# A change to a kernel

A Trainium2 kernel in raw Bass. Each change is traced through the code before it is run; then its result is given, and at the end why.

## The inputs

From the reference program:

~~~python
D_MODEL = 1024
BATCH = 1
SEQ = 512
DEPTH = 2
GRID_W = 64
CTX_LEN = 256
N_EVEN = (DEPTH + 1) // 2
N_ODD = DEPTH // 2
EPS = 1e-6
ML_HEADS = 4
ML_DK = 64
ML_DV = 128
ML_CHUNK = 64
SC_WIDTH = D_MODEL // 2
CONV_K = 3
HYB_SIZES = (ML_HEADS * ML_DK, ML_HEADS * ML_DK, ML_HEADS * ML_DV, ML_HEADS * ML_DV, 4 * ML_HEADS, SC_WIDTH, SC_WIDTH, SC_WIDTH)
HYB_IN = sum(HYB_SIZES)
HYB_OUT = ML_HEADS * ML_DV + SC_WIDTH
ATT_HEADS = 16
KV_HEADS = 4
HEAD_DIM = 64
ATT_IN = (ATT_HEADS + 2 * KV_HEADS) * HEAD_DIM
Q_BLOCK = 128
ROPE_THETA = 10000.0
MLP_HIDDEN = 4 * D_MODEL
DEPTH_2 = 1
CHUNK = 64
N_MEM = 256
SB_HEADS = 8
SB_HEAD_DIM = 64
SB_WIDTH = SB_HEADS * SB_HEAD_DIM
SB_BLOCK = 128
CONV_CH = 256
CONV_WIDTH = 31
SSM_CH = 256
SSM_GROUP = 16
SSM_GROUPS = SSM_CH // SSM_GROUP
SSM_STATE = 64
MIX_WIDTH = SB_WIDTH + CONV_CH + SSM_CH
IN_PROJ = 3 * SB_WIDTH + 2 * CONV_CH + SSM_CH
XA_HEADS = 4
XA_HEAD_DIM = D_MODEL // XA_HEADS
XA_WIDTH = XA_HEADS * XA_HEAD_DIM
def setup_inputs(seed=0):
    out = dict(first_inputs(seed))
    for name, value in second_inputs(seed + 1).items():
        if name != "x":
            out[name + "_2"] = value
    return out
def setup_inputs(seed=0):
    import zlib
    import numpy as np
    out = dict(_drawn_inputs(seed))
    spreads = {}
    factors = {'mlstm_norm_g': 6.261,
     'q_norm_g': 8.0,
     'k_norm_g': 8.0,
     'norm_mix_g_2': 6.666,
     'sb_q_norm_g_2': 8.0,
     'sb_k_norm_g_2': 8.0,
     'conv_dw_b_2': 7.826,
     'conv_ln_g_2': 8.0,
     'conv_ln_b_2': 8.0,
     'ssm_lam_re_2': 8.0,
     'ssm_lam_im_2': 3.111,
     'ssm_log_dt_2': 4.075,
     'ssm_b_re_2': 4.426,
     'ssm_b_im_2': 4.128,
     'ssm_c_re_2': 4.698,
     'ssm_c_im_2': 4.089,
     'branch_norm_g_2': 7.237,
     'norm_xa_g_2': 8.0,
     'norm_mem_g_2': 8.0,
     'xa_q_norm_g_2': 8.0,
     'xa_k_norm_g_2': 8.0,
     'norm_ffn_g_2': 8.0}
    for name, (base, spread) in spreads.items():
        noise = np.random.default_rng([zlib.crc32(name.encode()), seed]).standard_normal(out[name].shape)
        drawn = base * np.exp(spread * noise) if base else spread * noise
        out[name] = __import__('jax').numpy.asarray(drawn.astype(out[name].dtype))
    for name, factor in factors.items():
        out[name] = (out[name] * factor).astype(out[name].dtype)
    return out
~~~

## The kernel

This version passes the check below. Parts that the changes do not touch are left out, as marked.

~~~python
from contextlib import ExitStack
import numpy as np
import concourse.bass as bass
from concourse import mybir
F32 = mybir.dt.float32
F32R = mybir.dt.float32r
ALU = mybir.AluOpType
ACT = mybir.ActivationFunctionType
AX = mybir.AxisListType
P = 128
D = 1024
KC = D // P
NCTX = 256
NX = 512
NT = NCTX + NX
# ... lines 16 to 28 left out
TILE = KC * P
# ... lines 30 to 36 left out
C_ONE, C_ID, C_BLK, C_MF, C_MB, C_TRI, C_NEG, C_MS = range(8)
# ... lines 38 to 46 left out
PC = column_numbers([("ada_b", 96), ("n1g", 16), ("n2g", 16), ("conv_w", 12), ("mn_g", 4), ("gate_b", 4),
# ... lines 48 to 69 left out
def first(kind, nth=0):
# ... lines 71 to 80 left out
def block_program(nc, wstream, adastream, xin, mem, cvec, pcols, consts, ropes, ssm, small, out):
    stack = ExitStack()
    with stack:
        sems = {}
        def S(name):
            if name not in sems:
                sems[name] = stack.enter_context(nc.semaphore(name))
            return sems[name]
        base = nc.sbuf_base + (-nc.sbuf_base) % 64
        at = [base]
        def sb(name, shape, dt=F32, offset=None):
            size = 4 * int(np.prod(shape[1:]))
            if offset is None:
                offset = at[0]
                at[0] += size + (-size) % 32
            assert offset + size <= nc.sbuf_usable_end, (name, offset, size)
            return nc.alloc_sbuf_tensor_at(name, shape, dt, offset=offset)
        X = sb("X", [P, KC, NT])
# ... lines 99 to 110 left out
        MOD = sb("MOD", [P, 2, ADA_CHUNKS, 2])
# ... lines 112 to 114 left out
        AT = sb("AT", [P, KC, 2])
# ... lines 116 to 119 left out
        arena = at[0]
        HID = sb("HID", [P, HID_CHUNKS, 2, NT], F32R)
        T1 = sb("T1", [P, 2, NT])
        T2 = sb("T2", [P, 2, NT])
        ACC = sb("ACC", [P, NT])
        RS = sb("RS", [P, NT])
        SQ = T1
# ... lines 127 to 138 left out
        PS = nc.alloc_psum_tensor("PS", [P, 8, 512], F32)
        def const(i, rows=P, cols=P):
            return CST[0:rows, i, 0:cols]
        def pc(col, n=1, rows=P):
            return PCT[0:rows, col:col + n]
        def H(k):
            return (HA if k < 4 else HB)[:, k % 4]
        def bank(slot, r):
            return PS[:, 2 * slot, 0:NCTX] if r == "c" else PS[:, 2 * slot + 1, 0:NX]
# ... lines 148 to 153 left out
        def of_norm(n, step, value):
            order = ["0a", "0b", "1a", "1b", "2a", "2b", "2c"]
            if step in ("sq", "acc"):
                order.insert(3, "2m")
            elif step in ("scaled", "hi", "lo"):
                order.insert(4, "2m")
            def count(x):
                if step == "acc" and x not in ("0a", "2m"):
# ... lines 162 to 167 stand in the diff
            lo, hi = span(regions)
            return range(lo // P, hi // P)
        per = {"T": 16, "A": 8, "V": 8}
        freed_by = {"A": [0], "V": [0]}
        for _, who in PLAN:
            who = "V" if who == "W" else who
            for e in "AV":
                freed_by[e].append(freed_by[e][-1] + (e == who))
# ... lines 176 to 191 left out
        at_ = [arena + 71936]
# ... lines 193 to 206 left out
        REC = tiny("REC", [P, 2, ML_HEADS])
# ... lines 208 to 283 left out
        CH = sb("CH", [P, 2, NX + 32], offset=arena + 49152)
# ... lines 285 to 304 left out
        RSG = sb("RSG", [P, 3, NX], offset=arena + 61440)
        XQ = sb("XQ", [P, KC, NX], offset=arena + 16384)
        SQ3 = sb("SQ3", [P, 2, NX], offset=arena + 32768)
        HR3 = sb("HR3", [P, 2, NX], offset=arena + 36864)
        HT3 = sb("HT3", [P, 2, NX], offset=arena + 40960)
# ... lines 310 to 315 stand in the diff
            return PRM[:, i, :] if c is None else PRM[:, i, c:c + 1]
        MIX_ORDER = [4, 5, 0, 1, 2, 3, 6, 7]
        MIX_GROUP = [0, 0, 1, 1, 1, 1, 2, 2]
        MIX_FIRST = [1, 0, 1, 0, 0, 0, 1, 0]
# ... lines 320 to 335 left out
        HEADS3 = Head("hq", [(1 + 2 * h, [(XQ[:, 2 * h + i, :], PC["xqg"] + i) for i in range(2)], NX, C_ONE, 256)
# ... lines 337 to 342 left out
        def sb_bank(a, i, lo, hi=NX):
# ... lines 344 to 369 left out
        def _(sp):
            def load(dst, src, name):
                sp.dma_start(dst, src).then_inc(S(name), 16)
# ... lines 373 to 447 left out
            sp.wait_ge(S("tile_done"), T_OUT2)
# ... lines 449 to 490 left out
            pool.wait_ge(S("tile_done"), 25)
# ... lines 492 to 593 left out
            pool.wait_ge(S("tile_done"), T_OUT2)
# ... lines 595 to 606 left out
        def _(pe):
            seen = {}
# ... lines 609 to 648 left out
                mm.then_inc(S("tile_done"), 1)
            def gemm_pair(t, regions, src, q=0, nk=KC, ready=None, order=None):
                pe.wait_ge(S("w_lo"), q * per["T"] + t + 2)
                banks_free(t, q)
                order = order or list(range(nk))
                for k in order:
                    ready(k)
                    a = src(k)
                    for tt in (t, t + 1):
                        if k == order[0] and tt > t:
                            banks_free(tt, q)
                        for wp, ap in ((0, 0), (0, 1), (1, 0)):
                            for bk, lo, hi in parts(tt % 2, regions):
                                mm = pe.matmul(PS[:, bk, 0:hi - lo], HL[:, tt % RING, wp, k * P:(k + 1) * P], a[:, ap, lo:hi],
                                               start=(k == order[0] and (wp, ap) == (0, 0)),
                                               stop=(k == order[-1] and (wp, ap) == (1, 0)))
                        if k == order[-1]:
                            mm.then_inc(S("tile_done"), 1)
            def gemm_wide(t0, n, width, blocks, banks, ready=None):
                banks_free(t0, 0, wide=True)
                per = TILE // width
                for j in range(n):
# ... lines 671 to 678 left out
                    mm.then_inc(S("tile_done"), 1)
# ... lines 680 to 685 left out
            def gemm_banks(t0, n, blocks, banks, other=0, between=None):
                width, per = 512, TILE // 512
# ... lines 688 to 691 left out
                for j in range(n):
# ... lines 693 to 708 left out
                    mm.then_inc(S("tile_done"), 1)
# ... lines 710 to 712 left out
            def norm_sum(n, regions, squares=None):
                squares = squares or regions
                blocks, last = blocks_of(regions), blocks_of(squares)
                pe.wait_ge(S("norm_acc"), of_norm(n, "acc", KC - (n != "0a")))
                for b in blocks:
                    mm = pe.matmul(PS[:, 5, b:b + 1], ACC[:, b * P:(b + 1) * P], const(C_ONE)[:, 0:1], start=(b == blocks[0]),
                              stop=True, skip_group_check=(b != blocks[0]))
                if n != "0a":
                    keep_clock(2 if len(blocks) > 4 else 1)
                    pe.wait_ge(S("norm_sq"), of_norm(n, "sq", KC))
                for b in last if n != "0a" else ():
                    mm = pe.matmul(PS[:, 5, b:b + 1], SQ[:, (KC - 1) % 2, b * P:(b + 1) * P], const(C_ONE)[:, 0:1],
                                   start=False, stop=True, skip_group_check=True)
                mm.then_inc(S("norm_sum"), 1)
            def norm_spread(n, regions):
                if n != "0a":
                    keep_clock(2)
                pe.wait_ge(S("norm_root"), of_norm(n, "root", 1))
                for b in blocks_of(regions):
                    bk, o = (5, b) if b < NCTX // P else (6, b - NCTX // P)
                    mm = pe.matmul(PS[:, bk, o * P:(o + 1) * P], RS[:, b:b + 1].to_broadcast([P, P]), const(C_ID),
                                   start=True, stop=True)
# ... lines 735 to 740 stand in the diff
                        pe.wait_ge(S("norm_lo"), of_norm(n, "lo", k + 1))
                        seen[n] = k + 1
                return ready
            def mlp(layer, t0, regions):
                nid = f"{layer}b"
                def quarter(q, t):
                    gemm_pair(t, regions, H, ready=lambda k: pe.wait_ge(S("norm_lo"), of_norm(nid, "lo", k + 1)))
                    for j in range(2, 8):
                        gemm(t + j, regions, H)
                    for j in range(8):
                        def ready(k):
                            if j == 0:
                                pe.wait_ge(S("hid_ready"), q * 8 + 32 * layer + k + 1)
# ... lines 754 to 759 left out
            def key_turns():
                pe.wait_ge(S("free_A"), freed_by["A"][4])
# ... lines 762 to 780 left out
            def mlstm():
# ... lines 782 to 809 left out
                def sums(n):
                    d, b = ML_STEPS[n]
                    pe.wait_ge(S("masked"), n + 1)
                    if n:
                        pe.wait_ge(S("num_read"), n)
                    if n >= 2:
                        pe.wait_ge(S("state_new"), states_until(n - 1))
                    for c in range(2):
                        dst = PS[:, 4 + c, 0:2 * (ML_DV + 1)]
                        if n >= 2:
                            pe.matmul(dst, QW[:, n % 2, c, :], STATE[d][:, c, :], start=True, stop=True)
                        for i in range(2):
                            o = slice(i * (ML_DV + 1), (i + 1) * (ML_DV + 1))
                            mm = pe.matmul(dst[:, o], DT[:, n % 2, 2 * c + i, :], V1[:, b, 2 * c + i, :], start=(n < 2),
                                           stop=True, skip_group_check=(n >= 2))
                    mm.then_inc(S("summed"), 1)
                    if WITH_STATE[n]:
                        pe.wait_ge(S("k_weighted"), states_until(n + 1))
                        if n:
                            pe.wait_ge(S("state_new"), states_until(n))
                        for c in range(2):
                            pair = slice(2 * c, 2 * c + 2)
                            mm = pe.matmul(PS[:, STATE_BANK[c], 0:2 * (ML_DV + 1)],
                                           KW[:, n % 2, pair, :].rearrange("p h n -> p (h n)"),
                                           V1[:, b, pair, :].rearrange("p h n -> p (h n)"), start=True, stop=True)
                        mm.then_inc(S("state_sums"), 1)
# ... lines 836 to 873 left out
            ready = norm_ready("0a")
# ... lines 875 to 889 left out
            ready = None
# ... lines 891 to 1008 left out
            ready = norm_ready("2a")
# ... lines 1010 to 1095 left out
            def logits(c):
# ... lines 1097 to 1103 left out
                for n, (a, i) in enumerate(SB_LOGITS):
# ... lines 1105 to 1109 left out
                    mm = pe.matmul(sb_bank(a, i, lo), KS[p, c, lo:lo + P], QS[p, c, lo:NX], start=(n < 6), stop=True,
                                   skip_group_check=True)
                    if n < 2:
                        mm.then_inc(S("sb_first"), 1)
                for a, i in SB_MASKS:
                    pe.matmul(sb_bank(a, i, i * P, (i + 1) * P), const(C_ID), const(C_MS), start=False, stop=True,
                              skip_group_check=True).then_inc(S("sb_logits"), 1)
# ... lines 1117 to 1180 left out
                    mix_sum(6)
                    mix_sum(7)
                pe.wait_ge(S("mix_lo"), MIX_ORDER.index(m) + 1)
            gemm_pair(t, "x", H, ready=mix_ready, order=MIX_ORDER)
# ... lines 1185 to 1193 stand in the diff
                elif 2 <= i < 8:
                    gemm(t + i, "x", H)
                for j, job in enumerate(HEADS3.jobs):
                    if job[0] == i - 1:
                        head_sums(HEADS3, j)
# ... lines 1199 to 1231 left out
                    xa_turn(n - 2)
                if n >= 6 and n % 4 == 2:
                    xa_values((n - 6) // 4)
            gemm_pair(t, "x", H, ready=lambda k: pe.wait_ge(S("xa_low"), k + 1))
# ... lines 1236 to 1245 stand in the diff
                    def ready(k):
                        if j == 0:
                            pe.wait_ge(S("hid_ready"), 64 + before + k + 1)
                    gemm(t + 2 * n + j, "x", lambda k: HID[:, k], nk=n, ready=ready)
# ... lines 1250 to 1252 left out
        def _(act):
            def high(t, q=0):
                if isinstance(q, int) and q * per["T"] + t >= LAST_TILE:
                    return
                act.wait_ge(S(f"w_in{t % RAW_RING}"), q * (per["T"] * 16 // RAW_RING) + 16 * (t // RAW_RING + 1))
                if t >= RING or not isinstance(q, int):
                    act.wait_ge(S("tile_done"), q * per["T"] + t - RING + 1)
                act.activation(HL[:, t % RING, 0, :], RAW[:, t % RAW_RING, :], ACT.Copy).then_inc(S("w_hi"), 1)
            def tile(t, q=0):
                high(t + AHEAD, q)
                act.wait_ge(S("tile_done"), q * per["T"] + t + 1)
            def evac(t, regions, dst, func=ACT.Copy, scale=1.0, sem="free_A"):
# ... lines 1265 to 1268 left out
            def square(n, k, lo, hi, sem, value):
                act.wait_ge(S(sem), value)
                if k >= 2:
                    act.wait_ge(S("norm_acc"), of_norm(n, "acc", k - 1))
                act.activation(SQ[:, k % 2, lo:hi], X[:, k, lo:hi], ACT.Square).then_inc(S("norm_sq"), 1)
# ... lines 1274 to 1277 left out
            def norm_root(n, regions):
                act.wait_ge(S("norm_sum"), of_norm(n, "sum", 1))
                blocks = blocks_of(regions)
                r = RS[:, blocks[0]:blocks[-1] + 1]
                rsqrt([(r, PS[:, 5, blocks[0]:blocks[-1] + 1])], D, "norm_rsqrt")
                act.wait_ge(S("norm_rsqrt"), of_norm(n, "rsqrt", 1))
                act.activation(r, r, ACT.Exp, scale=-0.5).then_inc(S("norm_rsqrt"), 1)
            def norm_high(n, k, regions, bias):
                act.wait_ge(S("norm_scaled"), of_norm(n, "scaled", k + 1))
                for r in regions:
                    lo, hi = REG[r]
                    b = bias(k, "xc".index(r)) if bias else None
                    f = dict(bias=b) if bias else {}
                    a = act.activation(H(k)[:, 0, lo:hi], norm_buffer(k)[:, lo:hi], ACT.Identity if bias else ACT.Copy, **f)
                a.then_inc(S("norm_hi"), 1)
            def norm(n, regions, bias, between=None):
                for k in range(KC):
# ... lines 1295 to 1300 stand in the diff
                        tile(t0 + j, q)
                        if j >= 2:
                            act.wait_ge(S("hid_ready"), q * 8 + 32 * layer + j - 1)
                        for bk, lo, hi in parts((t0 + j) % 2, regions):
                            a = act.activation(T1[:, j % 2, lo:hi], PS[:, bk, 0:hi - lo], ACT.Relu)
                        a.then_inc(S("free_A"), 1)
                        act.wait_ge(S("free_A"), q * 8 + freed_by["A"][t0 + j] + 1)
                        lo, hi = span(regions)
                        act.activation(HID[:, j, 0, lo:hi], T1[:, j % 2, lo:hi], ACT.Square).then_inc(S("hid_hi"), 1)
# ... lines 1310 to 1322 left out
            act.activation(prm(R_DT), pc(PC["ldt"], KC), ACT.Exp).then_inc(S("prm_act"), 1)
            act.wait_ge(S("prm_dve"), 1)
            act.activation(prm(R_MAG), prm(R_T0), ACT.Exp).then_inc(S("prm_act"), 1)
            act.wait_ge(S("prm_dve"), 2)
            act.activation(prm(R_SIN), prm(R_T1), ACT.Sin)
            act.activation(prm(R_T2), prm(R_T1), ACT.Sin, scale=0.5).then_inc(S("prm_act"), 1)
# ... lines 1329 to 1331 left out
            act.activation(CVE[:, :, :], CV[:, :, :], ACT.Exp, scale=-1.0).then_inc(S("c_exp"), 1)
# ... lines 1333 to 1335 left out
            act.activation(CB[:, :, :], PS[:, 0:4, :].rearrange("p (v b) n -> p v (b n)", v=2),
                           ACT.Copy).then_inc(S("c_rows_read"), 1)
            norm_root("0a", "cx")
            for g in range(3):
# ... lines 1340 to 1342 left out
                act.activation(ROW[:, g * P:(g + 1) * P], PS[:, ROW_BANK[g], 0:P], ACT.Copy).then_inc(S("act_once"), 1)
# ... lines 1344 to 1355 left out
            for i in range(4):
# ... lines 1357 to 1361 left out
                if i == 0:
                    act.wait_ge(S("gate_rows"), 1)
                    act.activation(RB[:, :], RB[:, :], ACT.Exp, scale=-1.0).then_inc(S("gate_exp"), 1)
# ... lines 1365 to 1375 left out
                            act.wait_ge(S("tile_done"), t)
# ... lines 1377 to 1422 left out
            def first_half(n):
                d, b = ML_STEPS[n]
                act.wait_ge(S("inverse"), n + 1)
                for h in range(ML_HEADS):
                    a = act.activation(HS[:, b, h, :], numerators()[:, h // 2, h % 2, 0:ML_DV], ACT.Copy,
                                       scale=REC[:, n % 2, h:h + 1])
# ... lines 1429 to 1449 left out
            act.wait_ge(S("tile_done"), 25)
# ... lines 1451 to 1511 left out
            def head_high(j):
                act.wait_ge(S("hn_ready"), j + 1)
                act.activation(HSPLIT[j][0], HJOBS[j][2], ACT.Copy).then_inc(S("hn_high"), 1)
            for i in range(1, SLOTS + 2):
                if i < SLOTS:
                    tile(t)
                    for j, (slot, r, dst, g, _) in enumerate(HJOBS):
                        if slot != i:
                            continue
                        src = bank(t % 2, r)
# ... lines 1522 to 1526 left out
                    act.wait_ge(S("hn_square"), sum(x[0] <= i for x in HJOBS))
                    act.sem_inc(S("free_A"), 1)
# ... lines 1529 to 1541 left out
            def att_exp(g):
# ... lines 1543 to 1546 left out
                act.activation(full, halves(PS[:, 4 + g % 2, :]), ACT.Exp, scale=HEAD_DIM ** -0.5).then_inc(S("att_exp"), 1)
                act.wait_ge(S("att_exp"), g + 1)
                act.activation(high, full, ACT.Copy).then_inc(S("att_ph"), 1)
            def att_high(c):
                act.wait_ge(S("att_out"), 2 * c + 2)
                act.activation(H(c)[:, 0, NCTX:NT], RC[:, :], ACT.Copy).then_inc(S("att_high"), 1)
# ... lines 1553 to 1562 left out
            for i in range(8):
                tile(t)
                square("1b", i, NCTX, NT, "x_new", of_norm("1a", "x_new", i + 1))
                t += 1
            norm_root("1b", "cx")
            norm("1b", "x", shift((1, 3)))
            mlp(1, t, "x", "2a")
            t += 64
            def head_evac(hd, t, s, reg="x"):
                j = max(i for i in range(len(hd.jobs)) if hd.first_square[i] <= s)
                _, parts, n, _, _ = hd.jobs[j]
                dst, g = parts[s - hd.first_square[j]]
                tile(t)
# ... lines 1576 to 1583 stand in the diff
                _, _, n, _, dim = hd.jobs[j]
                act.wait_ge(S(hd.name + "_sum"), j + 1)
                if j >= 2:
                    act.wait_ge(S(hd.name + "_scaled"), j - 1)
                rsqrt([(hd.hr[:, j % 2, 0:n], PS[:, 5 + 2 * (j % 2), 0:n])], dim, hd.name + "_rsqrt")
                act.wait_ge(S(hd.name + "_rsqrt"), (3 if hd is HEADS2 else 2) * j + 1)
                act.activation(hd.hr[:, j % 2, 0:n], hd.hr[:, j % 2, 0:n], ACT.Exp,
                               scale=-0.5).then_inc(S(hd.name + "_rsqrt"), 1)
                if hd is HEADS2:
                    act.wait_ge(S(hd.name + "_rsqrt"), 3 * j + 2)
                    act.activation(hd.ht[:, j % 2, 0:n], hd.hr[:, j % 2, 0:n], ACT.Square).then_inc(S(hd.name + "_rsqrt"), 1)
            norm_root("2a", "x")
            norm("2a", "x", None)
            for i in range(2):
                tile(t)
                act.activation(UU[:, i, :].rearrange("p (i j) -> p i j", i=4),
                               bank(t % 2, "x").rearrange("p (j i) -> p i j", i=4), ACT.Copy).then_inc(S("free_A"), 1)
                t += 1
            for i in range(2):
                tile(t)
                act.activation(HT2[:, i, :], bank(t % 2, "x"), ACT.Exp, scale=-1.0).then_inc(S("free_A"), 1)
# ... lines 1605 to 1608 left out
            for i in range(17):
# ... lines 1610 to 1613 left out
                else:
# ... lines 1615 to 1617 left out
                    for b in range(4):
                        if b < 3:
                            act.wait_ge(S("bank_done"), 6 + b)
                        else:
                            act.wait_ge(S("tile_done"), t)
# ... lines 1623 to 1639 left out
            act.activation(HT2[:, 0, :], HT2[:, 0, :], ACT.Exp, scale=-0.5).then_inc(S("cv_rsqrt"), 1)
# ... lines 1641 to 1651 left out
            for g in range(4):
                act.wait_ge(S("bt_done"), g + 1)
                act.activation(BT[:, g // 2, 4 * (g % 2):4 * (g % 2) + 4, :],
                               PS[:, 4 + g % 2, :].rearrange("p (c n) -> p c n", n=P), ACT.Copy).then_inc(S("bt_ready"), 1)
# ... lines 1656 to 1659 left out
            def sb_ln(c, a):
                act.wait_ge(S("sb_abs"), 2 * c + a + 1)
                act.activation(AB[:, a], AB[:, a], ACT.Exp, scale=-1.0).then_inc(S("sb_ln"), 1)
                act.wait_ge(S("sb_ln"), 4 * c + 2 * a + 1)
                act.activation(AB[:, a], AB[:, a], ACT.Ln, bias=1.0).then_inc(S("sb_ln"), 1)
            def sb_weights(c, a):
                for i in (3, 2, 1, 0):
                    act.wait_ge(S("sb_args"), 8 * c + 4 * a + 4 - i)
                    act.activation(WT[a][:, sb_part(i)], sb_bank(a, i, i * P), ACT.Exp).then_inc(S("sb_weights"), 1)
            def state_copy(g):
                act.wait_ge(S("y_done"), g + 1)
                act.activation(X[:, 2 * g:2 * g + 2, 0:NCTX], PS[:, 7, :].rearrange("p (a n) -> p a n", n=NCTX),
                               ACT.Copy).then_inc(S("y_out"), 1)
            act.wait_ge(S("hm_scaled"), len(HEADS2.jobs))
            act.wait_ge(S("cv_act"), 1)
            for c in range(SB_PAIRS):
                for n in range(6):
                    a = sb_abs(c, n)
                a.then_inc(S("sb_abs"), 1)
                sb_ln(c, 0)
                for n in range(6, 8):
                    a = sb_abs(c, n)
                a.then_inc(S("sb_abs"), 1)
# ... lines 1683 to 1695 stand in the diff
                if c < AHEAD:
                    high(t + c)
            def mix_square(k):
                if k == 0:
# ... lines 1700 to 1706 left out
                act.activation(SQM[:, k % 2, :], mix_source(k), ACT.Square).then_inc(S("mix_square"), 1)
            def mix_root(g):
# ... lines 1709 to 1712 left out
                act.activation(RSG[:, g, :], RSG[:, g, :], ACT.Exp, scale=-0.5).then_inc(S("mix_rsqrt"), 1)
                act.wait_ge(S("mix_rsqrt"), 3 * g + 2)
                act.activation(NTM[:, g, :], RSG[:, g, :], ACT.Square).then_inc(S("mix_rsqrt"), 1)
            def mix_high(k):
                act.wait_ge(S("mix_scaled"), k + 1)
                act.activation(H(MIX_ORDER[k])[:, 0, NCTX:NT], TB[:, k % 4, :], ACT.Copy).then_inc(S("mix_hi"), 1)
            def gate(c):
                act.wait_ge(S("clamped"), CLAMPS + c + 1)
                act.activation(GT[:, c, :], GT[:, c, :], ACT.Exp, scale=-1.0).then_inc(S("glu_exp"), 1)
# ... lines 1722 to 1724 left out
                act.activation(GR[:, c, :], GR[:, c, :], ACT.Exp, scale=-1.0).then_inc(S("glu_exp"), 1)
# ... lines 1726 to 1740 left out
            mix_high(5)
            mix_square(7)
            mix_root(2)
            mix_high(6)
# ... lines 1745 to 1754 stand in the diff
                    t += 1
                for j, job in enumerate(HEADS3.jobs[:-1]):
                    if job[0] == i - 1:
                        heads_rsqrt(HEADS3, j)
            def xa_turned(n):
# ... lines 1760 to 1763 left out
                act.activation(XT[:, h % 2, :, b * P:(b + 1) * P], PS[:, 2 + n % 2, 0:NCTX].rearrange("p (k q) -> p k q", k=2),
                               ACT.Copy).then_inc(S("xa_turned"), 1)
            def xa_high(h):
                act.wait_ge(S("xa_values"), h + 1)
                for dc in range(2):
                    act.activation(H(2 * h + dc)[:, 0, NCTX:NT], PS[:, 4 + 2 * (h % 2) + dc, :],
                                   ACT.Copy).then_inc(S("xa_high"), 1)
            for n in range(16 + 3):
                if n < 16:
# ... lines 1773 to 1775 left out
                    act.activation(XP[:, n % 2, :], PS[:, n % 2, 0:NCTX], ACT.Exp, scale=256 ** -0.5,
                                   bias=SM2[:, 1, n:n + 1], accum_out=SM2[:, 2, n:n + 1]).then_inc(S("xa_exp"), 1)
                if n == 1:
                    heads_rsqrt(HEADS3, 3)
                if 2 <= n < 18:
                    xa_turned(n - 2)
                if n >= 6 and n % 4 == 2:
# ... lines 1783 to 1792 stand in the diff
            x = slice(NCTX, NT)
            def group(t, q, n, before):
                for j in range(n):
# ... lines 1796 to 1804 stand in the diff
                for j in range(8):
                    tile(t + 2 * n + j, q)
            with act.Fori(0, 2) as q:
                group(t, q, 8, 0)
            group(t + 48, 0, 6, 16)
            per.update(T=16, A=8, V=8)
        @block.vector
        def _(dve):
# ... lines 1813 to 1831 left out
            def acc_square(n, k, lo, hi):
                dve.wait_ge(S("norm_sq"), of_norm(n, "sq", k + 1))
                if k == 0:
                    a = dve.tensor_copy(ACC[:, lo:hi], SQ[:, 0, lo:hi])
                else:
                    dve.wait_ge(S("norm_acc"), of_norm(n, "acc", k))
                    a = dve.tensor_tensor(ACC[:, lo:hi], ACC[:, lo:hi], SQ[:, k % 2, lo:hi], ALU.add)
                a.then_inc(S("norm_acc"), 1)
            def norm_root(n, regions):
                dve.wait_ge(S("norm_rsqrt"), of_norm(n, "rsqrt", 2))
                blocks = blocks_of(regions)
                b = slice(blocks[0], blocks[-1] + 1)
                r, t = RS[:, b], RS[:, 8 + blocks[0]:9 + blocks[-1]]
                link(dve.tensor_tensor(t, r, r, ALU.mult))
                link(dve.scalar_tensor_tensor(t, PS[:, 5, b], D * EPS, t, ALU.add, ALU.mult))
                dve.scalar_tensor_tensor(r, t, 3.0 * D, r, ALU.subtract, ALU.mult).then_inc(S("norm_root"), 1)
            def norm_scale(n, k, regions):
                if k >= 4:
                    dve.wait_ge(S("norm_lo"), of_norm(n, "lo", k - 3))
# ... lines 1851 to 1855 left out
                a.then_inc(S("norm_scaled"), 1)
            def norm_low(n, k, regions, bias):
                dve.wait_ge(S("norm_hi"), of_norm(n, "hi", k + 1))
                for r in regions:
                    lo, hi = REG[r]
                    high = H(k)[:, 0, lo:hi].bitcast(F32)
                    if bias:
                        a = dve.scalar_tensor_tensor(H(k)[:, 1, lo:hi], norm_buffer(k)[:, lo:hi], bias(k, "xc".index(r)),
                                                     high, ALU.add, ALU.subtract)
                    else:
                        a = dve.tensor_tensor(H(k)[:, 1, lo:hi], norm_buffer(k)[:, lo:hi], high, ALU.subtract)
                a.then_inc(S("norm_lo"), 1)
            def norm(n, regions, bias=None):
                dve.wait_ge(S("norm_sum"), of_norm(n, "sum", 2))
                for k in range(KC):
                    norm_scale(n, k, regions)
# ... lines 1872 to 1877 stand in the diff
                for bk, lo, hi in parts(t % 2, regions):
                    for r in regions:
                        p, q = max(lo, REG[r][0]), min(hi, REG[r][1])
                        if p >= q:
                            continue
                        c = "xc".index(r)
                        src = PS[:, bk, p - lo:q - lo]
                        if gate is None:
                            a = dve.tensor_tensor(X[:, m, p:q], src, X[:, m, p:q], ALU.add)
                        else:
                            a = dve.scalar_tensor_tensor(X[:, m, p:q], src, MOD[:, gate[0], gate[1] * KC + m, c:c + 1],
                                                         X[:, m, p:q], ALU.mult, ALU.add)
                return a
            def residual_tiles(t, regions, gate, stage, next_norm):
                lo, hi = span(regions)
                for m in range(KC):
                    if m:
                        acc_square(next_norm, m - 1, lo, hi)
                    dve.wait_ge(S("tile_done"), t + m + 1)
                    residual(t + m, m, regions, gate).then_inc(S("x_new"), 1)
                    dve.wait_ge(S("x_new"), of_norm(stage, "x_new", m + 1))
                    dve.sem_inc(S("free_V"), 1)
                    if next_norm == "0b" and m < 6:
                        ada(40 + m)
            def mlp(layer, t0, regions, next_norm):
                lo, hi = span(regions)
                free0 = freed_by["V"][t0]
                def quarter(q):
                    def low(j):
                        dve.wait_ge(S("hid_v"), q * 8 + 32 * layer + j + 1)
                        dve.wait_ge(S("hid_hi"), q * 8 + 32 * layer + j + 1)
                        dve.tensor_tensor(HID[:, j, 1, lo:hi], T2[:, j % 2, lo:hi],
                                          HID[:, j, 0, lo:hi].bitcast(F32), ALU.subtract).then_inc(S("hid_ready"), 1)
                    for j in range(8):
                        dve.wait_ge(S("free_A"), q * 8 + freed_by["A"][t0 + j] + 1)
# ... lines 1913 to 1923 left out
                    for m in range(8):
# ... lines 1925 to 1927 left out
                        dve.wait_ge(S("tile_done"), q * 16 + t0 + 8 + m + 1)
# ... lines 1929 to 1940 left out
                            dve.sem_inc(S("x_new"), 1)
# ... lines 1942 to 1944 left out
            def ada(i, q=0, stride=0):
# ... lines 1946 to 1952 left out
                for v in range(2):
                    col = 2 * i + v
# ... lines 1955 to 1960 left out
            def modulation(layer, lo, hi):
                n = hi - lo
                b = pc(PC["ada_b"] + layer * ADA_CHUNKS + lo, n).unsqueeze(2).to_broadcast([P, n, 2])
                src = MOD[:, layer, lo:hi, :]
                if (layer, lo) == (0, 0):
                    dve.wait_ge(S("ada_pe_done"), COLUMNS_DONE)
                    src = PS[:, 4, 0:2 * n].rearrange("p (n c) -> p n c", c=2)
# ... lines 1968 to 1978 left out
                    dve.wait_ge(S("tile_done"), tiles)
            def plain_gains(c, col):
                link(dve.tensor_scalar(AT[:, :, c], pc(col, KC), -0.5 / D, None, ALU.mult))
# ... lines 1982 to 1997 left out
            src = prm(R_TH)
            for x in part:
                link(dve.scalar_tensor_tensor(prm(R_T1), prm(R_T3), -float(x), src, ALU.mult, ALU.add))
                src = prm(R_T1)
# ... lines 2002 to 2053 left out
            dve.wait_ge(S("tile_done"), 5)
# ... lines 2055 to 2084 left out
            def blocks(x):
# ... lines 2086 to 2103 left out
                dve.wait_ge(S("tile_done"), t + 2)
# ... lines 2105 to 2198 left out
            dve.wait_ge(S("tile_done"), 25)
# ... lines 2200 to 2234 left out
            dve.wait_ge(S("tile_done"), t + 2)
# ... lines 2236 to 2285 left out
            def att_max(n, b):
                u = 4 * n + b
                dve.wait_ge(S("att_rows"), u + 1)
                at_ = 2 * ((5 * n + b) % 2)
                src = PS[:, at_:at_ + 2, :].rearrange("p b n -> p (b n)")[:, 0:NT]
# ... lines 2291 to 2341 left out
            def heads_scale(hd, j):
                _, parts, n, _, dim = hd.jobs[j]
                r, total, sq = hd.hr[:, j % 2, 0:n], PS[:, 5 + 2 * (j % 2), 0:n], hd.ht[:, j % 2, 0:n]
                if hd is HEADS2:
                    dve.wait_ge(S(hd.name + "_rsqrt"), 3 * j + 3)
                else:
                    dve.wait_ge(S(hd.name + "_rsqrt"), 2 * j + 2)
                    link(dve.tensor_tensor(sq, r, r, ALU.mult))
                link(dve.scalar_tensor_tensor(total, total, dim * EPS, sq, ALU.add, ALU.mult))
                link(dve.scalar_tensor_tensor(total, total, 3.0 * dim, r, ALU.subtract, ALU.mult))
                for dst, _ in parts:
                    a = refined(dst, dst, total, dim)
                a.then_inc(S(hd.name + "_scaled"), 1)
# ... lines 2355 to 2367 left out
                dve.wait_ge(S("tile_done"), t + 2 * i + 4)
# ... lines 2369 to 2374 left out
            def taps(n):
                for k in range(tap[0], min(tap[0] + n, CONV_W)):
                    for c in range(2):
                        w = pc(PC["dww"] + c * CONV_W + k)
                        src = CH[:, c, k:k + NX]
# ... lines 2380 to 2434 left out
            def turn_in(u):
                dve.wait_ge(S("bu_done"), u + 1)
                o = slice(u % 2 * 2 * P, u % 2 * 2 * P + 2 * P)
                sums = PS[:, 7, :].rearrange("p (b n) -> p b n", b=2)
# ... lines 2439 to 2508 left out
            def mix_low(k):
                m = MIX_ORDER[k]
                dve.wait_ge(S("mix_hi"), k + 1)
                dve.tensor_tensor(H(m)[:, 1, NCTX:NT], TB[:, k % 4, :], H(m)[:, 0, NCTX:NT].bitcast(F32),
                                  ALU.subtract).then_inc(S("mix_lo"), 1)
# ... lines 2514 to 2542 left out
            mix_low(5)
            dve.wait_ge(S("glu_out"), 2)
            mix_root(2)
            mix_scale(6)
# ... lines 2547 to 2559 stand in the diff
                if part == 0:
                    dve.wait_ge(S("hq_rsqrt"), 8)
                    link(dve.tensor_tensor(sq, r, r, ALU.mult))
                elif part == 1:
                    link(dve.scalar_tensor_tensor(sq, total, 256 * EPS, sq, ALU.add, ALU.mult))
                elif part == 2:
                    link(dve.scalar_tensor_tensor(r, sq, 3.0 * 256, r, ALU.subtract, ALU.mult))
# ... lines 2567 to 2580 left out
            def xa_low(h):
                for dc in range(2):
                    k = 2 * h + dc
                    dve.wait_ge(S("xa_high"), k + 1)
                    dve.tensor_tensor(H(k)[:, 1, NCTX:NT], PS[:, 4 + 2 * (h % 2) + dc, :],
                                      H(k)[:, 0, NCTX:NT].bitcast(F32), ALU.subtract).then_inc(S("xa_low"), 1)
            for n in range(16 + 3):
                if n < 16:
                    xa_bias(n)
                if 1 <= n < 17:
                    xa_probs(n - 1)
                if 2 <= n < 7:
# ... lines 2593 to 2603 stand in the diff
                def low(j):
                    dve.wait_ge(S("hid_hi"), q * 8 + 64 + before + j + 1)
                    dve.tensor_tensor(HID[:, j, 1, x], VB[:, j % 2, x], HID[:, j, 0, x].bitcast(F32),
# ... lines 2607 to 2619 stand in the diff
                    dve.tensor_tensor(VB[:, j % 2, x], bank((t + 2 * j + 1) % 2, "x"), T1[:, j % 2, x],
                                      ALU.mult).then_inc(S("ffn_mid"), 1)
                    dve.wait_ge(S("ffn_mid"), at_ + 1)
                    dve.sem_inc(S("free_V"), 1)
                    if j:
                        low(j - 1)
                low(n - 1)
                for m in range(8):
                    dve.wait_ge(S("tile_done"), q * per["T"] + t + 2 * n + m + 1)
                    residual(t + 2 * n + m, m, "x", None).then_inc(S("free_V"), 1)
                    dve.wait_ge(S("free_V"), q * per["V"] + freed_by["V"][t + 2 * n + m + 1])
                    if before:
                        dve.sem_inc(S("x_new"), 1)
# ... lines 2633 to 2735 left out
def rope_tables():
# ... lines 2737 to 2741 left out
    col = (d // half) * 16 + d % 16
# ... lines 2743 to 2772 left out
~~~

## The check

Each version is built for the chip and then run in the instruction-level simulator with its race detector on. The run must end, and the outputs must be finite and agree with the reference within bounds. A version can fail by a data race, a semaphore race, a deadlock, NaN or inf, wrong values, a read of memory that it has not written, or a refusal by the build. The simulator fills memory that was never written with NaN and refuses most reads of bytes that still belong to an earlier tile.

## Change 1, to the kernel above

~~~diff
--- before.py
+++ after.py
@@ -162,6 +162,7 @@
                     return KC - 1
                 return {"sum": 2, "rsqrt": 2, "root": 1}.get(step, KC)
             return sum(count(x) for x in order[:order.index(n)]) + value
+        GAINS = {"2b": of_norm("2b", "scaled", 1), "2c": of_norm("2b", "scaled", 3 + KC)}
         def norm_buffer(k):
             return (T1 if k % 4 < 2 else T2)[:, k % 2]
         def blocks_of(regions):
@@ -310,6 +311,7 @@
         XP = sb("XP", [P, 2, NCTX], offset=arena + 45056)
         XT = sb("XT", [P, 2, 2, NX], offset=arena + 49152)
         VB = sb("VB", [P, 2, NT], offset=arena + 61440)
+        RF = sb("RF", [P, NX], offset=arena + 67584)
         (R_DT, R_MAG, R_TH, R_COS, R_SIN, R_FR, R_FI, R_W0C, R_W7N, R_W7C, R_W7S, R_T0, R_T1, R_T2, R_T3, R_AR,
          R_AI, R_LR, R_M4) = range(19)
         def prm(i, c=None):
@@ -735,6 +737,30 @@
                 mm.then_inc(S("norm_sum"), 1)
                 if n != "0a":
                     keep_clock(6 if n in ("0b", "1a") else 4)
+            def late_norm(n, regions):
+                blocks = blocks_of(regions)
+                def sums(src, first):
+                    for b in blocks:
+                        mm = pe.matmul(PS[:, 5, b:b + 1], src(b), const(C_ONE)[:, 0:1], start=(first and b == blocks[0]),
+                                       stop=True, skip_group_check=not (first and b == blocks[0]))
+                    return mm
+                pe.wait_ge(S("norm_acc"), of_norm(n, "acc", KC - 1))
+                sums(lambda b: ACC[:, b * P:(b + 1) * P], True)
+                def ready(k):
+                    if seen.get(n, 0) > k:
+                        return
+                    if k == 1:
+                        pe.wait_ge(S("norm_sq"), of_norm(n, "sq", KC))
+                        sums(lambda b: SQ[:, (KC - 1) % 2, b * P:(b + 1) * P], False).then_inc(S("norm_sum"), 1)
+                    if k == 4:
+                        pe.wait_ge(S("norm_root"), of_norm(n, "root", 1))
+                        for b in blocks:
+                            mm = pe.matmul(PS[:, 6, b * P - NCTX:(b + 1) * P - NCTX], RS[:, b:b + 1].to_broadcast([P, P]),
+                                           const(C_ID), start=True, stop=True)
+                        mm.then_inc(S("norm_sum"), 1)
+                    pe.wait_ge(S("norm_lo"), of_norm(n, "lo", k + 1))
+                    seen[n] = k + 1
+                return ready
             def norm_ready(n):
                 def ready(k):
                     if seen.get(n, 0) <= k:
@@ -1185,9 +1211,7 @@
             for j in range(2, 8):
                 gemm(t + j, "x", H)
             t += 8
-            norm_sum("2b", "x")
-            norm_spread("2b", "x")
-            ready = norm_ready("2b")
+            ready = late_norm("2b", "x")
             for i in range(9):
                 if i == 0:
                     gemm_pair(t, "x", H, ready=ready)
@@ -1236,10 +1260,9 @@
             for j in range(2, 8):
                 gemm(t + j, "x", H)
             t += 8
-            norm_sum("2c", "x")
-            norm_spread("2c", "x")
+            ready2c = late_norm("2c", "x")
             def group(t, n, before):
-                gemm_pair(t, "x", H, ready=lambda k: pe.wait_ge(S("norm_lo"), of_norm("2c", "lo", k + 1)))
+                gemm_pair(t, "x", H, ready=ready2c)
                 for j in range(2, 2 * n):
                     gemm(t + j, "x", H)
                 for j in range(8):
@@ -1295,6 +1318,20 @@
                     if k == 3 and between:
                         between()
                     norm_high(n, k, regions, bias)
+            def late_high(n, stage, k):
+                act.wait_ge(S("x_new"), of_norm(stage, "x_new", k + 1))
+                act.activation(H(k)[:, 0, NCTX:NT], X[:, k, NCTX:NT], ACT.Copy,
+                               scale=AT[:, k, 0:1]).then_inc(S("norm_hi"), 1)
+            def late_norm(n, stage):
+                act.wait_ge(S("norm_scaled"), GAINS[n])
+                late_high(n, stage, 0)
+                late_high(n, stage, 1)
+                square(n, KC - 1, NCTX, NT, "x_new", of_norm(stage, "x_new", KC))
+                late_high(n, stage, 2)
+                late_high(n, stage, 3)
+                norm_root(n, "x")
+                for k in range(4, KC):
+                    late_high(n, stage, k)
             def mlp(layer, t0, regions, next_norm):
                 def quarter(q):
                     for j in range(8):
@@ -1576,8 +1613,12 @@
                 if s >= 2:
                     jj = max(i for i in range(len(hd.jobs)) if hd.first_square[i] <= s - 2)
                     act.wait_ge(S(hd.name + "_sum"), jj + 1)
-                act.activation(dst, bank(t % 2, reg), ACT.Copy, scale=pc(g))
-                act.activation(hd.sq[:, s % 2, 0:n], bank(t % 2, reg), ACT.Square).then_inc(S(hd.name + "_square"), 1)
+                src = bank(t % 2, reg)
+                if hd is HEADS3:
+                    act.wait_ge(S("norm_scaled"), GAINS["2b"] + 2 + s)
+                    src = T1[:, s % 2, NCTX:NT]
+                act.activation(dst, src, ACT.Copy, scale=pc(g))
+                act.activation(hd.sq[:, s % 2, 0:n], src, ACT.Square).then_inc(S(hd.name + "_square"), 1)
                 act.wait_ge(S(hd.name + "_square"), s + 1)
                 act.sem_inc(S("free_A"), 1)
             def heads_rsqrt(hd, j):
@@ -1683,13 +1724,13 @@
                 sb_ln(c, 1)
                 if c:
                     act.wait_ge(S("sb_summed"), c)
+                if c == 3:
+                    state_copy(1)
                 sb_weights(c, 0)
                 if c == 1:
                     act.wait_ge(S("pe_once"), PE_ONCE["lag_sums"])
                     act.activation(KER[:, :, :], PS[:, 7, 0:2 * P].rearrange("p (g n) -> p g n", n=P),
                                    ACT.Copy).then_inc(S("act_once"), 1)
-                if c == 3:
-                    state_copy(1)
                 sb_weights(c, 1)
                 if c == 2:
                     state_copy(0)
@@ -1745,10 +1786,10 @@
             mix_high(7)
             for i in range(8):
                 tile(t)
-                square("2b", i, NCTX, NT, "x_new", of_norm("2a", "x_new", i + 1))
+                if i < KC - 1:
+                    square("2b", i, NCTX, NT, "x_new", of_norm("2a", "x_new", i + 1))
                 t += 1
-            norm_root("2b", "x")
-            norm("2b", "x", None)
+            late_norm("2b", "2a")
             for i in range(9):
                 if i < 8:
                     head_evac(HEADS3, t, i)
@@ -1783,10 +1824,10 @@
                     xa_high((n - 6) // 4)
             for i in range(8):
                 tile(t)
-                square("2c", i, NCTX, NT, "x_new", of_norm("2b", "x_new", i + 1))
+                if i < KC - 1:
+                    square("2c", i, NCTX, NT, "x_new", of_norm("2b", "x_new", i + 1))
                 t += 1
-            norm_root("2c", "x")
-            norm("2c", "x", None)
+            late_norm("2c", "2b")
             act.wait_ge(S("norm_lo"), of_norm("2c", "lo", KC))
             act.wait_ge(S("norm_hi"), of_norm("2c", "hi", KC))
             per.update(T=24, A=8, V=16)
@@ -1796,9 +1837,8 @@
                     tile(t + 2 * j, q)
                     if j >= 2:
                         act.wait_ge(S("ffn_mid"), q * 8 + before + j - 1)
-                    src = bank((t + 2 * j) % 2, "x")
-                    act.activation(T2[:, j % 2, x], src, ACT.Copy)
-                    act.activation(T1[:, j % 2, x], src, ACT.Exp, scale=-1.0).then_inc(S("free_A"), 1)
+                    act.wait_ge(S("free_A"), q * per["A"] + freed_by["A"][t + 2 * j + 1])
+                    act.activation(T1[:, j % 2, x], T2[:, j % 2, x], ACT.Exp, scale=-1.0).then_inc(S("ffn_step"), 1)
                     tile(t + 2 * j + 1, q)
                     act.wait_ge(S("ffn_mid"), q * 8 + before + j + 1)
                     act.activation(HID[:, j, 0, x], VB[:, j % 2, x], ACT.Copy).then_inc(S("hid_hi"), 1)
@@ -1872,6 +1912,22 @@
                     if k:
                         norm_low(n, k - 1, regions, bias)
                 norm_low(n, KC - 1, regions, bias)
+            def late_low(n, k):
+                dve.wait_ge(S("norm_hi"), of_norm(n, "hi", k + 1))
+                dve.scalar_tensor_tensor(H(k)[:, 1, NCTX:NT], X[:, k, NCTX:NT], AT[:, k, 0:1],
+                                         H(k)[:, 0, NCTX:NT].bitcast(F32), ALU.mult, ALU.subtract).then_inc(S("norm_lo"), 1)
+            def late_norm(n):
+                for k in range(4):
+                    late_low(n, k)
+                norm_root(n, "x")
+                for k in range(4, KC):
+                    late_low(n, k)
+                dve.wait_ge(S("norm_sum"), of_norm(n, "sum", 2))
+                dve.tensor_copy(RF[:, :], PS[:, 6, :]).then_inc(S("norm_scaled"), 1)
+                dve.wait_ge(S("norm_scaled"), GAINS[n] + 1)
+            def late_gains(n, col):
+                plain_gains(0, col)
+                dve.sem_inc(S("norm_scaled"), 1)
             def shift(layer):
                 return lambda k, c: MOD[:, layer[0], layer[1] * KC + k, c:c + 1]
             def residual(t, m, regions, gate):
@@ -2547,13 +2603,18 @@
             mix_scale(7)
             mix_low(6)
             mix_low(7)
+            late_gains("2b", PC["xag"])
             residual_tiles(t, "x", None, "2a", "2b")
             t += 8
-            plain_gains(0, PC["xag"])
-            norm_root("2b", "x")
-            norm("2b", "x")
-            for j in range(3):
-                heads_scale(HEADS3, j)
+            late_norm("2b")
+            for i in range(KC):
+                if i >= 2:
+                    dve.wait_ge(S("free_A"), freed_by["A"][t + i - 1])
+                dve.wait_ge(S("tile_done"), t + i + 1)
+                dve.tensor_tensor(T1[:, i % 2, NCTX:NT], RF[:, :], bank((t + i) % 2, "x"),
+                                  ALU.mult).then_inc(S("norm_scaled"), 1)
+                if i in (2, 4, 6):
+                    heads_scale(HEADS3, i // 2 - 1)
             t += 8
             def last_head(part):
                 r, total, sq = HR3[:, 1, :], PS[:, 7, :], HT3[:, 0, :]
@@ -2593,11 +2654,10 @@
                     last_head(n - 2)
                 if n >= 6 and n % 4 == 2:
                     xa_low((n - 6) // 4)
+            late_gains("2c", PC["ffng"])
             residual_tiles(t, "x", None, "2b", "2c")
             t += 8
-            plain_gains(0, PC["ffng"])
-            norm_root("2c", "x")
-            norm("2c", "x")
+            late_norm("2c")
             per.update(T=24, A=8, V=16)
             x = slice(NCTX, NT)
             def group(t, q, n, before):
@@ -2607,13 +2667,18 @@
                                       ALU.subtract).then_inc(S("hid_ready"), 1)
                 for j in range(n):
                     at_ = q * 8 + before + j
-                    dve.wait_ge(S("free_A"), q * per["A"] + freed_by["A"][t + 2 * j + 1])
+                    dve.wait_ge(S("tile_done"), q * per["T"] + t + 2 * j + 1)
+                    dve.tensor_tensor(T2[:, j % 2, x], RF[:, :], bank((t + 2 * j) % 2, "x"),
+                                      ALU.mult).then_inc(S("free_A"), 1)
+                    dve.wait_ge(S("ffn_step"), at_ * 5 + 1)
                     dve.tensor_scalar(T1[:, j % 2, x], T1[:, j % 2, x], 1.0, None, ALU.add).then_inc(S("ffn_step"), 1)
-                    dve.wait_ge(S("ffn_step"), at_ * 3 + 1)
+                    dve.wait_ge(S("ffn_step"), at_ * 5 + 2)
                     dve.reciprocal(T1[:, j % 2, x], T1[:, j % 2, x]).then_inc(S("ffn_step"), 1)
-                    dve.wait_ge(S("ffn_step"), at_ * 3 + 2)
+                    dve.wait_ge(S("ffn_step"), at_ * 5 + 3)
                     dve.tensor_tensor(T1[:, j % 2, x], T1[:, j % 2, x], T2[:, j % 2, x], ALU.mult).then_inc(S("ffn_step"), 1)
-                    dve.wait_ge(S("ffn_step"), at_ * 3 + 3)
+                    dve.wait_ge(S("ffn_step"), at_ * 5 + 4)
+                    dve.tensor_tensor(T1[:, j % 2, x], RF[:, :], T1[:, j % 2, x], ALU.mult).then_inc(S("ffn_step"), 1)
+                    dve.wait_ge(S("ffn_step"), at_ * 5 + 5)
                     dve.wait_ge(S("tile_done"), q * per["T"] + t + 2 * j + 2)
                     if j >= 2:
                         dve.wait_ge(S("hid_ready"), 64 + at_ - 1)
~~~

### Trace

1. Hunks in order.
 - `GAINS`: thresholds on `norm_scaled`.
 - `RF`: [P,512] fp32, bytes arena+67584 to 69632.
 - PE `late_norm`: banks 5 and 6, `norm_sum`, `norm_lo`; used for 2b and 2c.
 - ACT `late_high`/`late_norm`: H, X, AT, `norm_hi`.
 - `head_evac`: HEADS3 reads T1 instead of the bank.
 - `state_copy(1)` moves ahead of `sb_weights(3, 0)`.
 - ACT 2b and 2c tile loops square k<7; k=7 moves into `late_norm`.
 - ACT FFN: Exp reads T2, increments `ffn_step`; `free_A` moves to DVE.
 - DVE `late_low`, `late_norm`, `late_gains`; the query loop; the FFN scaling, with four `ffn_step` increments per j.

2. `norm_scaled` counts. Let B be the total before 2b. `GAINS["2b"]` = B+1, from `late_gains`. The RF copy makes B+2, and DVE waits `GAINS[n] + 1` = B+2. Query trips s=0, 3, 7 make B+3, B+6, B+10; ACT waits `GAINS["2b"] + 2 + s` = B+3, B+6, B+10. `GAINS["2c"]` = B+3+8 = B+11, and the next increment is the 2c `late_gains`: B+11. Only DVE increments here. Counts agree.

3. Other norm counts. `norm_acc` has KC-1 = 7 per such norm; `residual_tiles` calls `acc_square` for 0..6. ACT squares 0..6 in the loop and 7 in `late_norm`, so `norm_sq` stays 8. Square 7 writes SQ slot 1 after `norm_acc` reaches 6, past the read of square 5. `norm_hi` and `norm_lo` each get 8, `norm_sum` 2, and `norm_rsqrt` and `norm_root` are as before.

4. Can the late sum lock PE against ACT and DVE? PE at k=0 needs `norm_lo` 1, fed by `late_high(0)` and `late_low(0)`. At k=1 it needs `norm_sq` 8; ACT squares after its second high and waits nothing from PE there. PE then emits `norm_sum` 1 before waiting low 2. ACT does highs 2 and 3, then its root; DVE does lows 0..3, then its root. At k=4 PE waits `norm_root`, spreads into bank 6 and emits `norm_sum` 2. DVE lows 4..7 wait only ACT highs, then RF is copied. No cycle.

5. PSUM. The GEMM pair uses banks 1 and 3 (`2 * slot + 1`). The norm columns are in bank 5: one start at blocks[0], then accumulating writes. The PSUM page of the Trainium skill says a start clears the bits of its own bank and quadrants, so GEMM starts in other banks leave the partial sum alone. Columns 3..5 find clear bits and overwrite; the second pass adds. HEADS3's first sum writes bank 5 after PE has waited `norm_root`, which follows DVE's reads. Bank 6 in the query phase has only the RF copy as reader, and sums use 5 and 7.

6. Does 2c repeat its sums inside a runtime loop? ACT and DVE use `act.Fori` and `q`. PE's `group(t, n, before)` has no q: its wait is `64 + before + k + 1` and its tile numbers are plain, so each call carries its own constants. Its calls are left out, but this form fits Python unrolling. With `seen`, the first call sets seen to 8 and later calls return. If it were a runtime loop, its tile waits could not advance. Closed by the printed argument list.

7. H, X and AT. `late_high` starts after ACT's `tile` waits for all eight projection tiles, so PE has finished old H. `late_low` follows `norm_hi`. Both `late_high` and `late_low` read X after its `x_new`. AT for 2b is written before ACT's wait at B+1; AT for 2c is written after DVE waited all 2b highs, so ACT's reads are past. `plain_gains` wraps its operation in `link`.

8. Query loop, T1. i=0 and 1 overwrite SQ slots: slot 1's last reader is PE before `norm_sum` 1, slot 0's is DVE's accumulation of square 6, both behind `norm_sum` 2. At i=2 DVE waits `freed_by["A"][t + 1]`, covering tile t, whose ACT reads end before `free_A` through `hq_square`. At i=7 it covers tile t+5. The bank's reader is now DVE, but `free_A` comes after ACT waited DVE's increment, so PE's reuse of the bank is ordered.

9. Query loop, deadlock. DVE at i=2 writes T1, then `heads_scale(0)` waits `hq_rsqrt` 2. ACT evacuates s=2, needing `hq_sum` 1, which PE produces after tile t+2 from squares 0 and 1; then ACT runs rsqrt 0. Middle i=4 repeats this. At i=6 ACT's rsqrt 2 needs `hq_scaled` 1, produced at i=2. At i=7 DVE needs tile t+7, whose bank is released by tile t+5. It closes; job 3 stays with `last_head`.

10. FFN. DVE waits tile t+2j, writes T2 = RF*gate bank, increments `free_A`. ACT waits `freed_by["A"][t + 2 * j + 1]`, which counts that tile. `ffn_step` at at_=0: Exp 1, add 2, reciprocal 3, mult 4, RF mult 5; at at_=9 it runs 46..50; at 21, 106..110. DVE waits each. Could Exp j+1 be counted among j's steps? ACT first waits `ffn_mid` j+1, issued after DVE waited step 5. No semaphore race. The increments of `free_A` change engine, but DVE starts them after the attention chain and the 2c norm, all behind ACT's last increments.

11. FFN buffers. T2[j%2] is rewritten at j+2 after Exp j and the mult of j were waited. T1 at j>=2 is guarded by `ffn_mid` j-1, and at a group's start by ACT's own wait on the last `ffn_mid`. VB occupies 61440..67584; RF starts exactly at 67584, so no overlap. If VB covers ACC and RS, PE's reads of both end before `norm_sum` 2, which DVE waited. RF itself is written and read only by DVE, with a completion wait between.

12. Values and legality. H = X*AT carries the gain and -0.5/D; RF carries the negative refined root per token; the product has the former sign and scale. Queries are scaled before squares; gate gets RF before silu, and RF*silu multiplies the unscaled up bank. Each DVE operation has one PSUM input at most and a 4-byte dtype; the [P,1] scale is an allowed operand on ACT and DVE.

13. `state_copy(1)` now waits `y_done` 2 before `sb_weights(3, 0)`. If PE issued the second y only after those weights, this would lock. The deciding PE lines 1117 to 1180 are left out. Its destination X columns 0..255 and bank 7 are unchanged, and it still follows `state_copy(0)`. Likewise, names at arena+67584..69632 in left-out lines could still be live; the printed ones (RSG, VB) stop at 67584.

14. No printed line fails. The riskiest new access is the T1 write in the query loop, closed by `dve.wait_ge(S("free_A"), freed_by["A"][t + i - 1])`; the remaining risk is the moved state copy and unseen tenants of RF's bytes. The forecast is a pass.

Verdict before the run: it passes the check (chance of passing: 77 in 100).

### Result

The version passed the check. It also gave the right result on a Trainium2 chip.

## Why change 1 passed

A near version failed with a data race:

~~~text
RaceCondition: Single-core race (core 0)
READ(T1_66) without proper synchronization with prior op WRITE(T1_66) which is DVE instruction #1586, but this READ is only synchronized with DVE instructions through #1585.
Prior Instruction I-20841 : DVE TensorTensor wait:S[tile_done]>=224 out=[dt.float32@T1_66_set+256:[[1536, 128], [1, 512]]] in=[dt.float32@T1_66_set+256:[[1536, 128], [1, 512]], dt.float32@PS_set+1536:[[4096, 128], [1, 512]]] op=AluOpType.mult  update:S[norm_scaled]++1
[cut]
~~~

From that version to this one:

~~~diff
--- before.py
+++ after.py
@@ -312,4 +312,5 @@
         XT = sb("XT", [P, 2, 2, NX], offset=arena + 49152)
         VB = sb("VB", [P, 2, NT], offset=arena + 61440)
+        RF = sb("RF", [P, NX], offset=arena + 67584)
         (R_DT, R_MAG, R_TH, R_COS, R_SIN, R_FR, R_FI, R_W0C, R_W7N, R_W7C, R_W7S, R_T0, R_T1, R_T2, R_T3, R_AR,
          R_AI, R_LR, R_M4) = range(19)
@@ -1923,5 +1924,5 @@
                     late_low(n, k)
                 dve.wait_ge(S("norm_sum"), of_norm(n, "sum", 2))
-                dve.tensor_copy(SQ[:, 0, NCTX:NT], PS[:, 6, :]).then_inc(S("norm_scaled"), 1)
+                dve.tensor_copy(RF[:, :], PS[:, 6, :]).then_inc(S("norm_scaled"), 1)
                 dve.wait_ge(S("norm_scaled"), GAINS[n] + 1)
             def late_gains(n, col):
@@ -2611,5 +2612,5 @@
                     dve.wait_ge(S("free_A"), freed_by["A"][t + i - 1])
                 dve.wait_ge(S("tile_done"), t + i + 1)
-                dve.tensor_tensor(T1[:, i % 2, NCTX:NT], SQ[:, 0, NCTX:NT], bank((t + i) % 2, "x"),
+                dve.tensor_tensor(T1[:, i % 2, NCTX:NT], RF[:, :], bank((t + i) % 2, "x"),
                                   ALU.mult).then_inc(S("norm_scaled"), 1)
                 if i in (2, 4, 6):
@@ -2668,5 +2669,5 @@
                     at_ = q * 8 + before + j
                     dve.wait_ge(S("tile_done"), q * per["T"] + t + 2 * j + 1)
-                    dve.tensor_tensor(T2[:, j % 2, x], SQ[:, 0, NCTX:NT], bank((t + 2 * j) % 2, "x"),
+                    dve.tensor_tensor(T2[:, j % 2, x], RF[:, :], bank((t + 2 * j) % 2, "x"),
                                       ALU.mult).then_inc(S("free_A"), 1)
                     dve.wait_ge(S("ffn_step"), at_ * 5 + 1)
@@ -2677,5 +2678,5 @@
                     dve.tensor_tensor(T1[:, j % 2, x], T1[:, j % 2, x], T2[:, j % 2, x], ALU.mult).then_inc(S("ffn_step"), 1)
                     dve.wait_ge(S("ffn_step"), at_ * 5 + 4)
-                    dve.tensor_tensor(T1[:, j % 2, x], SQ[:, 0, NCTX:NT], T1[:, j % 2, x], ALU.mult).then_inc(S("ffn_step"), 1)
+                    dve.tensor_tensor(T1[:, j % 2, x], RF[:, :], T1[:, j % 2, x], ALU.mult).then_inc(S("ffn_step"), 1)
                     dve.wait_ge(S("ffn_step"), at_ * 5 + 5)
                     dve.wait_ge(S("tile_done"), q * per["T"] + t + 2 * j + 2)
~~~

The easiest break was the token factor's storage. The code sets `SQ = T1`, and the query loop writes `T1[:, i % 2, NCTX:NT]`. In the near version the factor sat in `SQ[:, 0, NCTX:NT]`, so trip i=0 multiplied the factor in place by the query bank. The message shows that: instruction #1586 has `T1_66_set+256` as both output and input, waits `tile_done` 224 and reads the bank at `PS_set+1536`.

The wait `GAINS[n] + 1` covers the copy, likely #1585. The reader is cut from the message; likely it is the i=1 multiply, which reads slot 0 again with no wait on i=0. A wait alone would still have left a factor already multiplied by query data, and the FFN writes T1 slot 0 as well.

`RF = sb("RF", [P, NX], offset=arena + 67584)` gives the factor its own bytes, starting where VB ends (61440 + 6144). After the copy and its wait, every printed access until the next norm's copy only reads RF.

The deciding rule comes from message and code: a DVE read of bytes an earlier DVE instruction wrote needs a wait or an explicit drain. The Trainium skill's VectorE page likewise says DRAIN does not make a same-engine read-after-write safe. The near version on a chip: not run.

The trace in hindsight. The forecast was right. Steps 8 and 11 decide it together: step 8 sees that the query trips overwrite SQ slots, and step 11 gives RF bytes beyond VB, with a completion wait after the copy. Neither draws the link that RF exists because a factor in SQ would be T1, and step 14 ranks the `free_A` guard on T1 as riskiest instead. Recounts hold: `norm_scaled` B+3, B+6, B+10; `ffn_step` 46..50 and 106..110; RF 67584 to 69632. Step 6 inferred unrolling from `group(t, n, before)` with its calls left out. Step 13 left open the moved `state_copy(1)` and unseen users of RF's bytes; the pass shows neither fails this check.

To carry over. When a change keeps a factor alive through a loop, resolve buffer aliases such as `SQ = T1` and check that no trip writes the factor's bytes, and that its first read waits for the write even on the same engine.
